# Four mixer layers (RWKV, gated linear attention, convolution, pooling) with feed-forward blocks

A Trainium2 kernel in Tile, and a series of changes to it. Each change is traced through the code, then its result is given.

The kernel carries 264 columns, 256 of a sequence and 8 of single decode steps, through a resident activation tile `hT` of eight 128-partition blocks; each layer runs a mixer and then a feed-forward block. Large projections split both operands into a high and a low part and accumulate three matmuls per block in PSUM banks, of which the tag `acc` has 3 and the tag `ps` has 5. Elementwise work is spread over VectorE, ScalarE and GpSimd by per-site strings such as `RWKV_ENGINES`, and plan strings interleave the steps of the generators. Many large SBUF tiles share the tag `slab` and many small ones the tag `t`. Semaphores follow from the tracked reads and writes of each tile, and `queue_after` adds issue-order edges where the activation table or a queue needs one.

## The inputs

The reference program's inputs, by name, type and shape:

~~~text
x_prompt: float32 [1, 256, 1024]
x_sample: float32 [8, 1, 1024]
state_rwkv_wkv: float32 [1, 8, 16, 64, 64]
state_rwkv_shift: float32 [1, 8, 1024]
state_gla: float32 [1, 8, 4, 128, 256]
state_conv: float32 [1, 8, 2, 1024]
state_pool: float32 [1, 8, 15, 1024]
norm_mix: float32 [4, 1024]
norm_ffn: float32 [4, 1024]
norm_final: float32 [1024]
ffn_up: float32 [4, 1024, 4096]
ffn_down: float32 [4, 4096, 1024]
rwkv_mu: float32 [1, 6, 1024]
rwkv_w_rkv: float32 [1, 3, 1024, 1024]
rwkv_w0: float32 [1, 1024]
rwkv_w1: float32 [1, 1024, 64]
rwkv_w2: float32 [1, 64, 1024]
rwkv_a0: float32 [1, 1024]
rwkv_a1: float32 [1, 1024, 64]
rwkv_a2: float32 [1, 64, 1024]
rwkv_g1: float32 [1, 1024, 160]
rwkv_g2: float32 [1, 160, 1024]
rwkv_k_k: float32 [1, 1024]
rwkv_k_a: float32 [1, 1024]
rwkv_r_k: float32 [1, 16, 64]
rwkv_ln_w: float32 [1, 1024]
rwkv_ln_b: float32 [1, 1024]
rwkv_wo: float32 [1, 1024, 1024]
gla_w_in: float32 [1, 1024, 3088]
gla_w_gk2: float32 [1, 16, 512]
gla_b_gk: float32 [1, 512]
gla_norm: float32 [1, 256]
gla_wo: float32 [1, 1024, 1024]
conv_w_in: float32 [1, 1024, 3072]
conv_w: float32 [1, 3, 1024]
conv_wo: float32 [1, 1024, 1024]
pool_w: float32 [1, 4, 256, 256]
pool_scale: float32 [1, 1024]
~~~

## The kernel

This version passes the check below. Parts that the changes do not touch are left out, as marked.

~~~python
from contextlib import ExitStack
import numpy as np
import concourse.bass as bass
import concourse.tile as tile
from concourse import mybir
F32 = mybir.dt.float32
F32R = mybir.dt.float32r
AF = mybir.ActivationFunctionType
ALU = mybir.AluOpType
AX = mybir.AxisListType
PSUM = bass.MemoryType.PSUM
NT = 264
NP = 256
NS = 8
D = 1024
PARAMS = ["mix0", "mix1", "mix2", "mix3", "ffn0", "ffn1", "ffn2", "ffn3", "final",
          "cw0", "cw1", "cw2", "pscale", "gnorm",
          "mu0", "mu1", "mu2", "mu3", "mu4", "mu5", "w0", "a0", "kk", "ka", "rk", "lnw", "lnb"]
PIX = {n: i for i, n in enumerate(PARAMS)}
LEVELS = [64, 32, 16, 8, 4, 2, 1]
CONSTS = ["ones", "eye"]
GCONSTS = [f"gl{b}" for b in LEVELS] + ["gstrict", "gincl", "eye16"]
RCONSTS = ["blk", "cen", "rmask", "rsel"]
CIX = {n: i for i, n in enumerate(CONSTS + GCONSTS + RCONSTS)}
def make_consts():
    c = np.zeros((128, len(CIX), 128), np.float32)
    i = np.arange(128)
    tau, t = i[:, None], i[None, :]
# ... lines 29 to 38 left out
    c[:, CIX["cen"]] = np.eye(128) - same / 64.0
    c[:, CIX["rsel"]] = t % 16 == t // 16 * 2 + tau // 64
    c[:, CIX["rmask"]] = np.where(t < 64, tau % 64 < t % 64, tau % 64 <= t % 64)
    c[:, CIX["gincl"]] = (tau <= t) / 16.0
    return c
def make_spread():
    h, m, f = np.arange(16)[:, None, None], np.arange(8)[None, :, None], np.arange(128)[None, None, :]
    return (h == m * 2 + f // 64).astype(np.float32)
def make_masks():
    m = np.zeros((128, len(LEVELS) + 1, 128), np.float32)
    i = np.arange(128)
    s, t = i[:, None], i[None, :]
    for n, b in enumerate(LEVELS):
        m[:, n] = (s // (2 * b) == t // (2 * b)) & (s % (2 * b) < b) & (t % (2 * b) >= b)
    m[:, len(LEVELS)] = s == t
    return m
def make_band():
    b = np.zeros((128, 4, 384), np.float64)
    s, t = np.arange(128)[:, None], np.arange(256)[None, :]
    for gi in range(4):
# ... lines 59 to 62 left out
class K:
    def __init__(self, ctx, tc, I, O, first):
        self.tc, self.nc, self.I, self.O = tc, tc.nc, I, O
        nc = self.nc
        def pool(name, bufs, **kw):
            return ctx.enter_context(tc.tile_pool(name=name, bufs=bufs, **kw))
# ... lines 69 to 78 left out
        self.prm = self.cp.tile([128, len(PARAMS), 8], F32, name="prm")
        self.cst = self.cp.tile([128, 2, 128], F32, name="cst")
        nc.gpsimd.memset(self.cst[:, 0, :], 1.0)
        self.zero = self.cp.tile([128, 24], F32, name="zero")
        nc.vector.memset(self.zero, 0.0)
        self.cix = {"zero": self.zero, "ones": self.cst[:, 0, :], "eye": self.cst[:, 1, :]}
        self.hT = self.res.tile([128, 8, NT], F32, name="hT")
# ... lines 86 to 92 left out
        self.eps6 = self.cp.tile([128, 1], F32, name="eps6")
        nc.vector.memset(self.eps6, 1e-6)
        self.eps5 = self.cp.tile([128, 1], F32, name="eps5")
        nc.vector.memset(self.eps5, 1e-5)
        self.epsg = self.cp.tile([128, 1], F32, name="epsg")
        nc.vector.memset(self.epsg, 64e-5)
    def C(self, name):
        return self.cix[name]
    def phase_consts(self, names, after=None):
        t = self.php.tile([128, len(GCONSTS), 128], F32, name="ph", tag="ph")
        i = CIX[names[0]]
        self.load(t[:, 0:len(names)], self.I["cst"][:, i:i + len(names)], after)
        self.cix.update({n: t[:, j, :] for j, n in enumerate(names)})
        return t
    def P(self, name, m):
        i = PIX[name]
        return self.prm[:, i, m:m + 1]
    def slab(self, shape, name, dt=F32):
        return self.slabp.tile(shape, dt, name=name, tag="slab")
    def t(self, name, shape=None, dt=F32, bufs=None):
        return self.tmp.tile(shape or [128, NT], dt, name=name, tag="t")
    def bank(self, name="ps", tag="ps"):
        return self.ps.tile([128, 512], F32, name=name, tag=tag, bufs={"acc": 3, "ps": 5}[tag])
    def load(self, out, src, after=None):
        i = self.nc.sync.dma_start(out, src)
        if after is not None:
            self.queue_after(i, after)
        return i
    def queue_after(self, i, after):
        self.tc.add_manual_dep(i.ins, after.ins.name,
                               mybir.DependencyInfo(mybir.DependencyClass.NoSync, mybir.DependencyReason.DATA),
                               reason="issue order")
        return i
    def act_set(self, name, after=()):
        i = self.nc.scalar.preload_act_table_set(name)
        for x in after:
            self.queue_after(i, x)
        return i
    def on(self, site, i):
        e = self.engines[site][i] if site in self.engines else site
        return {"A": self.nc.scalar, "V": self.nc.vector, "G": self.nc.gpsimd}[e]
# ... lines 134 to 144 left out
    def tt(self, site, i, out, x, y, op):
        return self.on(site, i).tensor_tensor(out, x, y, op=op)
    def new_x(self):
        h = [self.slab([128, 4, NT], "xh", F32R) for _ in range(2)]
        l = [self.slab([128, 4, NT], "xl", F32R) for _ in range(2)]
        return h, l
    @staticmethod
    def at(x, m):
        return x[m // 4][:, m % 4, :]
    def split(self, X, m, x, site=("A", "V"), i=0):
        h, l = self.at(X[0], m), self.at(X[1], m)
        self.put(site[0], i, h, x)
        self.tt(site[1], i, l, x, h.bitcast(F32), ALU.subtract)
    def store(self, dst, src):
        self.nc.gpsimd.dma_start(dst, src)
    def wload(self, src, shape, site=("A", "V"), i=0):
        return self.wsplit(self.wraw(src, shape), shape, site=site, i=i)
    def wraw(self, src, shape):
        w = self.wr.tile(shape, F32, name="wraw", tag="wraw")
        self.nc.sync.dma_start(w, src)
        return w
    def wsplit(self, w, shape, place=None, site=("A", "V"), i=0):
        h, l = [place(shape, n, F32R) if place else self.wh.tile(shape, F32R, name=n, tag=n) for n in ("whi", "wlo")]
        self.put(site[0], i, h, w)
        self.tt(site[1], i, l, w, h.bitcast(F32), ALU.subtract)
        return h, l
    def mm3(self, acc, h, l, xh, xl, first, last):
        mm = self.nc.tensor.matmul
        mm(acc, h, xh, start=first, stop=False)
        mm(acc, h, xl, start=False, stop=False)
        mm(acc, l, xh, start=False, stop=last)
    def mm3x(self, acc, xh, xl, h, l, first, last):
        mm = self.nc.tensor.matmul
        mm(acc, xh, h, start=first, stop=False)
        mm(acc, xh, l, start=False, stop=False)
        mm(acc, xl, h, start=False, stop=last)
    def proj_pair(self, W, c0, X, evac):
        for _ in self.proj_steps(W, c0, X, evac):
            pass
# ... lines 184 to 199 left out
            def load(kc):
                return self.wload(W[kc * 256:(kc + 1) * 256, half * 512:(half + 1) * 512]
                                  .rearrange("(k p) c -> p k c", p=128), [128, 2, 512])
            def some(kc, w, mi):
                for kk in range(2):
                    k = kc * 2 + kk
                    cs = slice(mi * 128, (mi + 1) * 128)
                    self.mm3(accs[mi][:, :NT], w[0][:, kk, cs], w[1][:, kk, cs], self.at(X[0], k), self.at(X[1], k),
                             k == 0, k == nk - 1)
# ... lines 209 to 233 left out
    def ss_new(self):
        return []
# ... lines 236 to 265 left out
                nc.tensor.matmul(pp[:, NT + t:NT + t + 1], x[:, t * 128:(t + 1) * 128], self.C("ones")[:, 0:1], start=f, stop=l)
        r, c, q = [self.slab([128, n], x) if cols else self.t(x) for x in ("rstd", "rsc", "rsq")]
        self.rs_ins = self.rsq(r, pp, 1.0 / 1024, self.eps6, 1e-6, c, q)
        return r
    def resid(self, m, acc):
        return self.nc.vector.tensor_tensor(self.hT[:, m, :], acc, self.hT[:, m, :], op=ALU.add)
    def ffn(self, li, ss, X, next_prep, between):
        nc = self.nc
        rs = self.rstd(ss)
        up, down = self.I["ffn_up"][li], self.I["ffn_down"][li]
        sh = [self.slab([128, 4, NT], "sh", F32R) for _ in range(8)]
        sl = [self.slab([128, 4, NT], "sl", F32R) for _ in range(8)]
        for pr in range(16):
            if pr > 0:
                next(self.later, None)
            def evac(mi, acc, pr=pr):
                m = pr * 2 + mi
                t = self.t("ft")
                nc.vector.scalar_tensor_tensor(t, acc, 0.0, rs, op0=ALU.max, op1=ALU.mult)
                h, l = sh[m // 4][:, m % 4, :], sl[m // 4][:, m % 4, :]
                nc.scalar.activation(h, t, AF.Square)
                s = self.t("fs")
                nc.gpsimd.tensor_tensor(s, t, t, op=ALU.mult)
                nc.vector.tensor_tensor(l, s, h.bitcast(F32), op=ALU.subtract)
            self.proj_pair(up, pr * 256, X, evac)
        def evac2(m, acc):
            self.resid(m, acc)
            next_prep(m)
        self.wo_proj(down, (sh, sl), 32, evac2, between)
    def mixer_out(self, W, li, Y, between=iter(())):
        ss, X = self.ss_new(), self.new_x()
        def evac(m, acc):
            self.resid(m, acc)
            self.norm_prep(m, ss, f"ffn{li}", X)
        self.wo_proj(W, Y, 8, evac, between, True)
        return ss, X
RWKV_ENGINES = {
    "u": "VV", "du": "VG", "mix0": "VAGVVAVV", "mix2": "VVVVVVVG", "mix3": "VVVVVVVV", "mix5": "VVVAGAVV", "hi0":
    "VVVGVVGA", "lo0": "VGVGGGVV", "hi2": "AVVVVVVA", "lo2": "GGGGGGGV", "hi3": "AAVGVGGA", "lo3": "GVGVGVVV",
    "whk": "AAAVVVAA", "wlk": "VGVVGGVV", "whv": "VVVVVVVA", "wlv": "GGVGVGVG", "whr": "AVAVAAVA", "wlr":
    "GVVGGGGG", "kk": "AAAVVAAV", "ka": "VGVAAVGG", "dcl": "GV", "vec": "GAGGGAGV", "ak": "GVVVVVGG", "ak1":
    "GAGVAVGG", "bb": "VGGGVVVV", "bk": "VVVVVGVG", "xd": "VVAVAVAAAAAAAVAV", "xt": "VAVAAAAAAAAVAAVA", "mt":
    "AAVAGAAV", "mq": "AAVAVVAA", "v": "AVVVAVVV", "vec4": "AVVVAVGV", "rb": "AGAGGVVAAAAAAGGA", "vec5": "AVVAAAAV",
    "bd": "AAAVAGAVAVGGAAAAAAVGAAVAAAAGAAAA", "bt": "AAAAAAVA", "gT": "AVAAAAAV", "gq": "VAVAVV", "gg":
    "VGVGVVVVVGVV", "gb": "VVVGVGGGVVGG", "gh": "VVVGVGGVVVVG", "gl": "GVGGVGVVVVGV", "vr": "AA", "dT": "GGVGGGVG",
    "dr": "VVVVVVVV", "xv": "AVAAAAAAVVAVAVVVAAVA", "us": "AAVVAAAA", "sd": "GGGVGGVGGGVGGGGG", "sa":
    "AVAVAAAAAAAAAAAV", "ys": "VVVVAVAAVAAVAAAA",
}
RWKV_PLAN = """
G R X h X X e X x0 R l0 X x1 X z z h x2 X h X z h a z z h a h a a x3 x4 k0 h a a k0 a a h z z z R t k0 d5 d4 d2
k0 d3 k1 R d6 k1 d1 k1 R k1 k2 K0 d0 V V R k2 R V k2 R V k2 V d7 k3 V V V K0 v0 K0 v0 v0 I0 k3 k3 k3 v0 K1 v1 I0
v1 v1 K1 I0 v1 K1 v2 v2 w00 v2 I1 v2 v3 I1 v3 v3 r0 v3 r0 I1 w01 w10 r0 y0 r0 s b1 b0 r1 r1 T100 T000 s r1 r1
w11 r2 r2 s b3 r2 g3 r2 r3 b2 r3 T001 s r3 T101 b4 g2 s r3 b7 g4 b5 T010 g7 s l1 s D0 D1 b6 T011 g0 T110 y1 l2
g6 s S00 S01 S01 S00 w21 S01 T111 g1 l3 O0 w30 S00 S11 w20 O0 S10 D0 w31 S11 S10 S11 S21 D2 D2 D3 D3 O1 w41 S10
w40 S21 S20 S20 S20 S21 O2 O2 S31 D1 S30 S30 g5 S31 O1 S31 N0 S30 N0 Y P n O3 O3 N1 N1 N0 N1 N1 N2 N2 N2 N0 N2
"""
def rwkv_early(k):
    nc = k.nc
    hw, hg1, g1b, gb = k.t("hw"), k.t("hg1"), k.slab([128, 8, 128], "g1b"), k.slab([128, 1024], "gb")
    for x in (hw, hg1, g1b, gb):
        nc.vector.memset(x, 0.0)
    k.zeroed = hw, hg1, g1b, gb
    st = k.res.tile([128, 8, NS], F32, name="shst")
    k.load(st, k.I["shiftT"])
    mu = k.prm[:, PIX["mu1"]:PIX["mu4"] + 1:3, :].rearrange("p i m -> p m i").unsqueeze(3).to_broadcast([128, 8, 2, 64])
    wm, wd = k.slab([128, 8, 2, 64], "wam"), k.slab([128, 8, 2, 64], "wad")
    tbl = k.act_set("natural_log_exp_and_others")
    mm, V, G, A = nc.tensor.matmul, nc.vector, nc.gpsimd, nc.scalar
    warm = k.bank()
    for i in range(14):
        mm(warm[:, 0:128], k.C("ones"), k.C("ones"), start=True, stop=True)
    x, sq = [[k.slab([128, 4, NT], n) for _ in range(2)] for n in ("xg", "sq0")]
    def part(t, a):
        return t[a // 2][:, a % 2 * 2:a % 2 * 2 + 2, :]
    for a in range(4):
        h = k.hT[:, 2 * a:2 * a + 2, :]
        k.queue_after(A.activation(part(sq, a), h, AF.Square), tbl)
        g = k.prm[:, PIX["mix0"], 2 * a:2 * a + 2].unsqueeze(2).to_broadcast([128, 2, NT])
        G.tensor_tensor(part(x, a), h, g, op=ALU.mult)
        if a % 2:
            V.tensor_tensor(part(sq, a - 1), part(sq, a - 1), part(sq, a), op=ALU.add)
    tot = V.tensor_tensor(part(sq, 0), part(sq, 0), part(sq, 2), op=ALU.add)
    k.queue_after(V.tensor_tensor(wm, k.wa, mu, op=ALU.mult), tot)
    V.tensor_tensor(wd, k.wa, wm, op=ALU.subtract)
    pp = k.bank("pss")[:, :NT]
    for i in range(2):
        tot = mm(pp, k.C("ones"), sq[0][:, i], start=(i == 0), stop=(i == 1))
    rs, t0, t1 = k.t("rs0"), k.t("lo0"), k.t("lo1")
    k.rsq(rs, pp, 1.0 / 1024, k.eps6, 1e-6, k.t("rsc"), k.t("rsq"))
    k.act_set("sigmoid_and_others", [k.exp_ins])
    acc = [k.bank("acc", "acc") for _ in range(2)]
    for i, w, y, n in ((1, wm, x, slice(0, NP)), (1, wm, None, slice(NP, NT)), (0, wd, x, slice(0, NT))):
        for m in range(8):
            p = mm(acc[i][:, n], w[:, m].rearrange("p i c -> p (i c)"), k.at(y, m)[:, n] if y else st[:, m],
                   start=(m == 0), stop=(m == 7))
            k.queue_after(p, tot)
    V.tensor_tensor(t1[:, 0:NP], acc[1][:, 0:NP], rs[:, 0:NP], op=ALU.mult)
    return rs, (x, st, t0, t1, acc)
def rwkv_low(rs, t0, t1, acc, V):
    V.tensor_tensor(t0, acc[0][:, :NT], rs, op=ALU.mult)
    V.tensor_tensor(t0[:, 1:NP], t0[:, 1:NP], t1[:, 0:NP - 1], op=ALU.add)
    V.tensor_tensor(t0[:, NP:], t0[:, NP:], acc[1][:, NP:NT], op=ALU.add)
    return t0
def rwkv_layer(k, rs, X):
    nc, I, O = k.nc, k.I, k.O
    mm, tr = nc.tensor.matmul, nc.tensor.transpose
    V, G, A = nc.vector, nc.gpsimd, nc.scalar
    eye = k.C("eye")
    LO, HI = slice(0, 64), slice(64, 128)
    OWN, OTH = (LO, HI), (HI, LO)
    at = k.at
    def two(name):
        return [k.slab([128, 4, NT], name) for _ in range(2)]
    def chunks(x):
        return x[:, :, :NP].rearrange("p m (c t) -> p m c t", c=4)
    xg, st, *low = X
    hw, hg1, g1b, gb = k.zeroed
    fresh = k.t("fresh")
    G.memset(fresh, 1.0)
    G.memset(fresh[:, 0:NP:64], 0.0)
    G.memset(fresh[:, NP:], 0.0)
    wa2 = k.slab([128, 1024], "wa2")
    k.load(wa2[0:64, :], I["rwkv_w2"])
    k.load(wa2[64:128, :], I["rwkv_a2"])
    ka1 = k.res.tile([128, 8], F32, name="ka1")
    V.tensor_scalar(ka1, k.prm[:, PIX["ka"], :], -1.0, 1.0, op0=ALU.mult, op1=ALU.add)
    u, du = two("u"), two("du")
    so = k.res.tile([128, 8, 1 + NS], F32, name="shso")
    for a in range(2):
        k.tt("u", a, u[a], xg[a], rs.unsqueeze(1).to_broadcast([128, 4, NT]), ALU.mult)
    for a in range(2):
        U, W = u[a], du[a]
        k.tt("du", a, W[:, :, 1:NP], U[:, :, 0:NP - 1], U[:, :, 1:NP], ALU.subtract)
        G.tensor_scalar(W[:, :, 0:1], U[:, :, 0:1], -1.0, None, op0=ALU.mult)
        G.tensor_tensor(W[:, :, NP:], st[:, 4 * a:4 * a + 4, :], U[:, :, NP:], op=ALU.subtract)
        G.tensor_copy(so[:, 4 * a:4 * a + 4, :], U[:, :, NP - 1:])
    k.store(O["shiftT"], so)
    k.phase_consts(RCONSTS)
    def mixed(j, m, x):
        if k.on(f"mix{j}", m) is V:
            V.scalar_tensor_tensor(x, at(du, m), k.P(f"mu{j}", m), at(u, m), op0=ALU.mult, op1=ALU.add)
            return
        k.put(f"mix{j}", m, x, at(du, m), k.P(f"mu{j}", m))
        G.tensor_tensor(x, x, at(u, m), op=ALU.add)
    def xsplit(j, X):
        X.extend(k.new_x())
        for m in range(8):
            x = k.t("lx")
            mixed(j, m, x)
            k.split(X, m, x, (f"hi{j}", f"lo{j}"), m)
            yield
    sw, sig = two("sw"), []
    def decay_low():
        low[:] = [rwkv_low(rs, *low, V)]
        sig.append(A.activation(hw[LO, :], low[0][LO, :], AF.Tanh))
        G.memset(low[0][LO, :], 0.0)
    def decay_logs():
        for m in range(8):
            acc = k.bank()[:, :NT]
            mm(acc, wa2[:, m * 128:(m + 1) * 128], hw, start=True, stop=True)
            sig.append(A.activation(at(sw, m), acc, AF.Sigmoid, bias=k.P("w0", m)))
            yield
    aT = two("aT")
    def rates():
        for m in range(8):
            acc = k.bank()[:, :NT]
            mm(acc, wa2[:, m * 128:(m + 1) * 128], low[0], start=True, stop=True)
            sig.append(A.activation(at(aT, m), acc, AF.Sigmoid, bias=k.P("a0", m)))
            yield
    Xk, Xv, Xr = [], [], []
    g1a = k.slab([128, 8, 128], "g1a")
    g1v = I["rwkv_g1"].rearrange("(k p) c -> p k c", p=128)
    k.load(g1a, g1v[:, :, 0:128])
    k.load(g1b[:, :, 32:64], g1v[:, :, 128:160])
    hg0 = k.t("hg0")
    tbl = []
    def gate_in():
        acc0, acc1 = k.bank(), k.bank()
        for m in range(8):
            x = k.t("lx")
            mixed(5, m, x)
            mm(acc0[:, :NT], g1a[:, m, :], x, start=(m == 0), stop=(m == 7))
            mm(acc1[:, :NT], g1b[:, m, :], x, start=(m == 0), stop=(m == 7))
            if m < 7:
                yield
        sig.append(A.activation(hg0, acc0[:, :NT], AF.Sigmoid))
        sig.append(A.activation(hg1[32:64], acc1[32:64, :NT], AF.Sigmoid))
        yield
    def table():
        tbl.append(k.act_set("natural_log_exp_and_others", sig))
    vec = k.res.tile([128, 6, 8, NS], F32, name="vec", tag="big0")
    dcl = k.res.tile([128, 8, 4], F32, name="dcl")
    BK, AKa, AR = [[[None] * 2 for _ in range(2)] for _ in range(3)]
    BT = BK
    Xd, Xt = k.slab([128, 8, 4, 32], "Xd"), k.slab([128, 8, 4, 32], "Xt")
    kk0, k2, Dc, Di = two("kk0"), two("k2"), two("Dc"), two("Di")
    step = -float(np.exp(-0.5))
    def decays(m):
        x = at(sw, m)
        V.tensor_tensor_scan(x, fresh, x, 0.0, op0=ALU.mult, op1=ALU.add)
        k.queue_after(A.activation(at(Dc, m), x, AF.Exp, scale=step), tbl[0])
        k.queue_after(A.activation(at(Di, m)[:, :NP], x[:, :NP], AF.Exp, scale=-step), tbl[0])
    def ev_k(m, acc):
        k.put("kk", m, at(kk0, m), acc, k.P("kk", m))
        t = k.t("kt")
        k.put("ka", m, t, at(aT, m), k.P("ka", m), ka1[:, m:m + 1])
        V.tensor_tensor(at(k2, m), acc, t, op=ALU.mult)
    def flat(x):
        return x.rearrange("p m t -> p (m t)")
    sel = k.C("rsel").rearrange("p (m h) -> p m h", m=8)
    spread = gb[0:16].rearrange("h (m f) -> h m f", m=8)
    k.load(spread, I["spread"])
    k.load(gb[32:64], I["rwkv_g2"][128:160])
    def keys(a):
        kk, sq = kk0[a], k.slab([128, 4, NT], "ksq")
        A.activation(sq, kk, AF.Square)
        yield
        p, x, c = k.bank("pss")[0:8, :NT], k.t("kx", [8, NT]), k.t("kc", [8, NT])
        for mi in range(4):
            mm(p, sel[:, mi, 0:8], sq[:, mi], start=(mi == 0), stop=(mi == 3))
        V.tensor_scalar(x, p, 1e-24, 2.0 ** 20, op0=ALU.max, op1=ALU.mult)
        A.activation(c, x, AF.Ln)
        A.activation(c, c, AF.Exp, scale=-0.5)
        V.scalar_tensor_tensor(x, x, -0.5, c, op0=ALU.mult, op1=ALU.mult)
        V.tensor_tensor(x, x, c, op=ALU.mult)
        V.scalar_tensor_tensor(c, x, 1.5, c, op0=ALU.add, op1=ALU.mult)
        yield
        for mi in range(4):
            p = k.bank("pkk")[:, :NT]
            mm(p, spread[0:8, mi], c, start=True, stop=True)
            V.scalar_tensor_tensor(kk[:, mi], kk[:, mi], 2.0 ** 10, p, op0=ALU.mult, op1=ALU.mult)
        V.scalar_tensor_tensor(flat(aT[a]), flat(aT[a]), -1.0, flat(kk), op0=ALU.mult, op1=ALU.mult)
        hs = slice(4 * a, 4 * a + 4)
        k.put("dcl", a, dcl[:, hs, :], chunks(Dc[a])[:, :, :, 63])
        for i, x in enumerate((kk, Dc[a], aT[a], k2[a])):
            k.put("vec", a * 4 + i, vec[:, i, hs, :], x[:, :, NP:])
        yield
    def inner(a):
        kkc, Dcc, Dic, bc, k2c = [chunks(x) for x in (kk0[a], Dc[a], Di[a], aT[a], k2[a])]
        for cp in range(2):
            cs = slice(2 * cp, 2 * cp + 2)
            bk = BK[a][cp] = k.slab([128, 4, 2, 2, 64], "BK")
            ak = AKa[a][cp] = k.slab([128, 2, 4, 2, 64], "AKa")
            for par in range(2):
                o = OWN[par]
                G.memset(ak[OTH[par], par], 0.0)
                n = a * 4 + cp * 2 + par
                k.tt("ak", n, ak[o, par, :, :, 1:64], kkc[o, :, cs, 1:64], Dcc[o, :, cs, 0:63], ALU.mult)
                k.put("ak1", n, ak[o, par, :, :, 0:1], kkc[o, :, cs, 0:1])
                k.tt("bb", n, bk[o, :, :, par, :], bc[o, :, cs], Dic[o, :, cs], ALU.mult)
                k.tt("bk", n, bk[o, :, :, 1 - par, :], k2c[o, :, cs], Dic[o, :, cs], ALU.mult)
            yield
            for mp in range(2):
                ms = slice(a * 4 + mp * 2, a * 4 + mp * 2 + 2)
                p = k.bank("pA")
                for mi in range(2):
                    for cc in range(2):
                        col = (mi * 2 + cc) * 128
                        mm(p[:, col:col + 128].rearrange("p (h t) -> p h t", h=2),
                           bk[:, mp * 2 + mi, cc].rearrange("p i t -> p (i t)"), ak[:, :, mp * 2 + mi, cc, :],
                           start=True, stop=True)
                pv = p.rearrange("p (m c h t) -> p h m c t", m=2, c=2, h=2)
                for par in range(2):
                    o, q = OWN[par], OTH[par]
                    n = a * 8 + cp * 4 + mp * 2 + par
                    k.put("xd", n, Xd[o, ms, cs, :], pv[o, par, :, :, 0:32])
                    k.put("xt", n, Xt[o, ms, cs, :], pv[o, par, :, :, 32:64])
                    V.tensor_tensor(ak[q, par, mp * 2:mp * 2 + 2].rearrange("p m c t -> p (m c) t"),
# ... lines 534 to 536 left out
    MT = [k.slab([128, 16, 64], "MT") for _ in range(2)]
    def solve():
# ... lines 539 to 543 left out
        Z = k.slab([128, 32, 32], "Zs")
# ... lines 545 to 578 left out
    def ev_v(m, acc):
        k.put("v", m, at(vT, m), acc)
        k.put("vec4", m, vec[:, 4, m, :], at(vT, m)[:, NP:])
# ... lines 582 to 620 left out
    def gate_load():
        k.load(g2a, I["rwkv_g2"][0:128])
    def gate(m):
        pg, ms = k.bank("pg")[:, :NT], slice(m * 128, (m + 1) * 128)
        mm(pg, g2a[:, ms], hg0, start=True, stop=False)
        mm(pg, gb[:, ms], hg1, start=False, stop=True)
        V.scalar_tensor_tensor(at(bg, m), at(bg, m), k.P("lnb", m), pg, op0=ALU.add, op1=ALU.mult)
        k.put("gT", m, at(gT, m), pg, k.P("lnw", m))
    Y = k.new_x()
    GROUPS = (((0, 128),), ((128, 64), (NP, NS)), ((192, 64),))
    ys = {}
    def y_tile(g, a):
        if (g, a) not in ys:
            ys[g, a] = k.slab([128, 4, sum(n for _, n in GROUPS[g])], "ya")
        return ys[g, a]
    def gnorm(g):
# ... lines 637 to 644 left out
        for m in range(8):
            mm(pv, sel[:, m], at(q, m), start=(m == 0), stop=(m == 7))
        r, x, c = [k.t(nm, [16, n]) for nm in ("gnr", "gnx", "gnc")]
        k.rsq(r, pv, 1.0 / 64, k.epsg[0:16], 64e-5, c, x)
        yield
        for a in range(2):
# ... lines 651 to 656 left out
            for i, (lo, w) in enumerate(GROUPS[g]):
                xv, cs, j = q[a][:, :, at0:at0 + w], slice(lo, lo + w), g * 4 + a * 2 + i
                k.tt("gg", j, xv, xv, gT[a][:, :, cs], ALU.mult)
                k.tt("gb", j, xv, xv, bg[a][:, :, cs], ALU.add)
                h, l = Y[0][a][:, :, cs], Y[1][a][:, :, cs]
                k.put("gh", j, h, xv)
# ... lines 663 to 665 left out
    vt = k.res.tile([128, 9, 64], F32, name="vt", tag="big1")
    br = k.res.tile([128, 2], F32, name="br")
# ... lines 668 to 685 left out
    def kb(i):
        return vt[:, i, :].unsqueeze(1).to_broadcast([128, 16, 64])
    def vb(x):
        return x.unsqueeze(2).to_broadcast([128, 16, 64])
    def decode_load(qv):
        wS[qv] = k.slab([128, 16, 64], "wS")
        for h2 in range(2):
            k.load(wS[qv][OWN[h2]].rearrange("p v k -> p (v k)"), Ssrc[h2][:, :, qv * 1024:(qv + 1) * 1024])
    def decode(qv):
        S, vs = wS[qv], slice(qv * 16, (qv + 1) * 16)
        for n, (i, out) in enumerate(((0, sav), (6, ysm))):
            T = k.slab([128, 16, 64], "wT")
            k.tt("dT", qv * 2 + n, T, S, kb(i), ALU.mult)
            k.on("dr", qv * 2 + n).tensor_reduce(out[:, vs], T, axis=AX.X, op=ALU.add)
            yield
    def decode_out():
        V.scalar_tensor_tensor(ysm, sav, br[:, 0:1], ysm, op0=ALU.mult, op1=ALU.add)
        V.scalar_tensor_tensor(ysm, vt[:, 4], br[:, 1:2], ysm, op0=ALU.mult, op1=ALU.add)
    def decode_update(qv):
        decode_load(qv)
        yield
        S, vs, T = wS[qv], slice(qv * 16, (qv + 1) * 16), [k.slab([128, 16, 64], "wT") for _ in range(2)]
        G.tensor_tensor(S, S, kb(1), op=ALU.mult)
        G.tensor_tensor(T[0], vb(vt[:, 4, vs]), kb(3), op=ALU.mult)
        V.tensor_tensor(T[1], vb(sav[:, vs]), kb(2), op=ALU.mult)
        G.tensor_tensor(T[0], T[0], T[1], op=ALU.add)
        V.tensor_tensor(S, S, T[0], op=ALU.add)
# ... lines 713 to 722 left out
    XV = [[None, None] for _ in range(5)]
    def new_xv(c):
        for par in range(2):
            XV[c][par] = k.slab([128, 8, 2, 64], "XV")
            if c == 0:
                G.memset(XV[0][par][OWN[par], :, 0, :], 0.0)
    def values(w, a):
        p = k.bank("pvt")
        for mi in range(4):
            v, cs = vT[a][:, mi, :], slice(mi * 128, (mi + 1) * 128)
            if w == 0:
                mm(p[HI, cs], v[:, 0:64], eye, start=True, stop=True)
            elif w == 4:
                tr(p[LO, cs], v[:, 192:256], eye)
            else:
                tr(p[:, cs], v[:, (w - 1) * 64:(w + 1) * 64], eye)
# ... lines 739 to 791 left out
    def state_out():
        for par in range(2):
            k.store(O["wkv_p"][OWN[par]], XV[4][par][OWN[par], :, 0, :])
    def pair(n, X, pr, evac):
        return k.proj_steps(I["rwkv_w" + n], pr * 256, tuple(X), lambda mi, acc: evac(pr * 2 + mi, acc),
                            ("wh" + n, "wl" + n), 2 * pr)
# ... lines 798 to 805 left out
GLA_ENGINES = {
# ... lines 807 to 811 left out
GLA_PLAN = [
# ... lines 813 to 847 left out
def gla_layer(k, ss, X):
    nc, I, O = k.nc, k.I, k.O
    W = I["gla_w_in"]
    mm, tr = nc.tensor.matmul, nc.tensor.transpose
    V, G, A = nc.vector, nc.gpsimd, nc.scalar
# ... lines 853 to 855 left out
    ST = slice(NP, NT)
    qT, kT = k.slab([128, 4, NT], "qT"), k.slab([128, 4, NT], "kT")
    vT = [k.slab([128, 4, NT], "vT") for _ in range(2)]
    def q_pair(pr):
        def ev(mi, acc):
            V.scalar_tensor_tensor(qT[:, pr * 2 + mi, :], acc, 128 ** -0.5, rs, op0=ALU.mult, op1=ALU.mult)
        return k.proj_steps(W, pr * 256, X, ev, ("gwh", "gwl"), 0 + 2 * pr)
    def k_pair(pr):
        def ev(mi, acc):
            V.tensor_tensor(kT[:, pr * 2 + mi, :], acc, rs, op=ALU.mult)
        return k.proj_steps(W, 512 + pr * 256, X, ev, ("gwh", "gwl"), 4 + 2 * pr)
    def v_pair(pr):
        def ev(mi, acc):
            m = pr * 2 + mi
            V.tensor_tensor(vT[m // 4][:, m % 4, :], acc, rs, op=ALU.mult)
        return k.proj_steps(W, 1024 + pr * 256, X, ev, ("gwh", "gwl"), 8 + 2 * pr)
# ... lines 872 to 875 left out
        def ev(mi, acc):
            m = pr * 2 + mi
            V.tensor_tensor(gs[m // 4][:, m % 4, :], acc, rs, op=ALU.mult)
# ... lines 879 to 882 left out
    def gate_in():
        V.memset(ga, 1.0)
        acc = k.bank("gl")[:, :NT]
        for kk in range(8):
            for i in range(2):
                mm(acc[0:32], wgl[:, kk, :], k.at(X[i], kk), start=(kk == 0 and i == 0), stop=(kk == 7 and i == 1))
        V.tensor_tensor(ga[0:32, :], acc[0:32, :], rs[0:32, :], op=ALU.mult)
# ... lines 890 to 902 left out
    XS = k.slab([128, 2, 4, 128], "gXS")
    XC = k.slab([128, 2, 4, 128], "gXC")
    EX, ZQ = [[], []], [[], []]
# ... lines 906 to 918 left out
    def keyed(t, hd):
        ex, tok = EX[t][hd], slice(t * 128, (t + 1) * 128)
        k.tt("ek", t * 4 + hd, ex, ex, kT[:, hd, tok].unsqueeze(1).to_broadcast([128, 7, 128]), ALU.mult)
    def from_start():
        p = k.bank("gE2")
        for hd in range(4):
            mm(p[:, hd * 128:(hd + 1) * 128], lsf[:, 1, hd * 128:(hd + 1) * 128], k.C("gincl"), start=True, stop=True)
        A.activation(XC[:, 0], p, AF.Exp)
# ... lines 927 to 945 left out
    KT = k.slab([128, 2, 4, 128], "gKT")
    def across():
        V.tensor_tensor(XC[:, 1], XC[:, 0], qT[:, :, 128:256], op=ALU.mult)
        for t in range(2):
            k.tt("xs", t, XS[:, t], XS[:, t], kT[:, :, t * 128:(t + 1) * 128], ALU.mult)
    def across2():
        p = k.bank("gA")
        for hd in range(4):
            mm(p[:, hd * 128:(hd + 1) * 128], XS[:, 0, hd, :], XC[:, 1, hd, :], start=True, stop=True)
        k.put("ax", 0, att[0][:, :, 128:256], p.rearrange("p (h t) -> p h t", h=4))
        V.tensor_tensor(XS[:, 0], XS[:, 0], XC[:, 0, :, 127:128].to_broadcast([128, 4, 128]), op=ALU.mult)
    def keys_out(t):
        p = k.bank("gKT")
        for hd in range(4):
            tr(p[:, hd * 128:(hd + 1) * 128], XS[:, t, hd, :], eye)
        k.put("kt", t, KT[:, t], p)
    Vt = [k.slab([128, 1024], f"gV{t}") for t in range(2)]
    def values(pr):
        p = k.bank("gVt")
        for t in range(2):
            for mi in range(2):
                m = pr * 2 + mi
                tr(p[:, (t * 2 + mi) * 128:(t * 2 + mi + 1) * 128], vT[m // 4][:, m % 4, t * 128:(t + 1) * 128], eye)
        for t in range(2):
            k.put("vt", pr * 2 + t, Vt[t][:, pr * 256:(pr + 1) * 256], p[:, t * 256:(t + 1) * 256])
    oT = [k.slab([128, 4, NT], "goT") for _ in range(2)]
    def out(hd):
        p = k.bank("go")
        for vt in range(2):
            vc = slice(hd * 256 + vt * 128, hd * 256 + (vt + 1) * 128)
            o = p[:, vt * 256:(vt + 1) * 256]
            mm(o, Vt[0][:, vc], att[0][:, hd, :], start=True, stop=False)
            mm(o[:, 128:256], Vt[1][:, vc], att[1][:, hd, :], start=False, stop=True)
        k.put("ot", hd, oT[hd // 2][:, (hd % 2) * 2:(hd % 2) * 2 + 2, 0:NP], p.rearrange("p (v t) -> p v t", v=2))
    def state(hp):
        p = k.bank("gS")
        for h2 in range(2):
            hd = hp * 2 + h2
            for t in range(2):
                mm(p[:, h2 * 256:(h2 + 1) * 256], KT[:, t, hd, :], Vt[t][:, hd * 256:(hd + 1) * 256],
                   start=(t == 0), stop=(t == 1))
        sp = k.slab([128, 2, 256], "gSp")
        k.put("sp", hp, sp, p)
        k.store(O["gla_p"][hp * 2:hp * 2 + 2].rearrange("h k v -> k h v"), sp)
    e = k.res.tile([128, 4, NS], F32, name="gdec")
    pick = k.res.tile([128, NS], F32, name="gpick")
    G.memset(pick, 0.0)
    qk = k.res.tile([128, 4, NS], F32, name="gqk")
    sv = k.res.tile([128, 4, 2, NS], F32, name="gsv")
    qz = k.slab([128, 4 * NS, 32], "gqz", F32R)
    G.tensor_copy(qz, k.C("zero")[:, 0:1].unsqueeze(2).to_broadcast([128, 4 * NS, 32]))
    def decode_gate():
        p = k.bank("gdp")
        for hd in range(4):
            mm(p[:, hd * NS:(hd + 1) * NS], lss[0:NS, hd * 128:(hd + 1) * 128], k.C("eye16")[0:NS, 0:NS], start=True, stop=True)
        i = A.activation(e, p[:, 0:4 * NS], AF.Exp)
        k.queue_after(G.tensor_tensor(pick[0:24], eye[0:24, 0:8], eye[0:24, 8:16], op=ALU.add), i)
        G.tensor_tensor(pick[0:24], pick[0:24], eye[0:24, 16:24], op=ALU.add)
        qe, qp = k.t("gqe", [128, 4, NS]), qz.rearrange("p (h b) j -> p h (b j)", h=4)
        h, l = [qp[:, :, i * NS:256:33] for i in range(2)]
        G.tensor_tensor(qe, qT[:, :, ST], e, op=ALU.mult)
        A.copy(h, qe)
        G.tensor_tensor(l, qe, h.bitcast(F32), op=ALU.subtract)
    ks, vs = k.slab([128, 512], "gks", F32R), k.slab([128, 1024], "gvs", F32R)
    def zeros(x):
        G.tensor_copy(x, k.C("zero")[:, 0:1].to_broadcast([128, x.shape[1]]))
    st = k.slab([128, 12, 24], "gst", F32R)
    def decode_keys():
        zeros(ks)
        x = k.t("gqkx", [128, 4, NS])
        V.tensor_tensor(x, qT[:, :, ST], kT[:, :, ST], op=ALU.mult)
        A.copy(st[:, 0:4, 0:8], kT[:, :, ST])
        A.copy(st[:, 0:4, 8:16], kT[:, :, ST])
        V.tensor_tensor(st[:, 0:4, 16:24], kT[:, :, ST], st[:, 0:4, 0:8].bitcast(F32), op=ALU.subtract)
        p = k.bank("gks")
        mm(p[:, 0:32], k.C("ones"), x.rearrange("p h b -> p (h b)"), start=True, stop=True)
        A.copy(qk, p[:, 0:32].rearrange("p (h b) -> p h b", h=4))
        p = k.bank("gks")
        for hd in range(4):
            tr(p[0:24, hd * 128:(hd + 1) * 128], st[:, hd, :].bitcast(F32), eye)
        A.copy(ks[0:24], p[0:24, :])
    def decode_values(a):
        s, v = st[:, 4 + 4 * a:8 + 4 * a, :], vT[a][:, :, ST]
        if a == 0:
            zeros(vs)
        A.copy(s[:, :, 0:8], v)
        A.copy(s[:, :, 16:24], v)
        V.tensor_tensor(s[:, :, 8:16], v, s[:, :, 0:8].bitcast(F32), op=ALU.subtract)
        G.tensor_tensor(sv[:, 2 * a:2 * a + 2], v.rearrange("p (h v) b -> p h v b", v=2),
                        qk[:, 2 * a:2 * a + 2].unsqueeze(2).to_broadcast([128, 2, 2, NS]), op=ALU.mult)
        p = k.bank("gvs")
        for m in range(4):
            tr(p[0:24, m * 128:(m + 1) * 128], s[:, m, :].bitcast(F32), eye)
        A.copy(vs[0:24, a * 512:(a + 1) * 512], p[0:24, :])
    S, Sp = {}, {}
    def of(g, h):
        return g // 4, g % 4 * 2 + h
    def decode_load(g):
        S[g] = k.slab([128, 2, 2, 256], "gSs")
        k.load(S[g], I["state_gla"][g])
    def decode_split(g, h):
        Sp[g, h] = x = k.slab([128, 2, 2, 256], "gSq", F32R)
        k.put("sh", g * 2 + h, x[:, 0], S[g][:, h])
        k.tt("sl", g * 2 + h, x[:, 1], S[g][:, h], x[:, 0].bitcast(F32), ALU.subtract)
    def decode_update(g, h):
        hp, b = of(g, h)
        km, p = k.t("gkm", [128, 256], F32R), k.bank("gkv")
        k.put("km", g * 2 + h, km, ks[:, hp * 256:hp * 256 + 256].bitcast(F32), pick[:, b:b + 1])
        for i in range(2):
            mm(p[:, i * 256:(i + 1) * 256], km[:, i * 128:(i + 1) * 128], vs[:, (hp * 2 + i) * 256:(hp * 2 + i + 1) * 256],
               start=True, stop=True)
        for i in range(2):
            V.scalar_tensor_tensor(S[g][:, h, i], S[g][:, h, i], e[:, hp * 2 + i, b:b + 1], p[:, i * 256:(i + 1) * 256],
                                   op0=ALU.mult, op1=ALU.add)
        if h == 1:
            k.store(O["gla_s"][g], S[g])
    po, met, sd, od = {}, [0, 0], {}, []
    def decode_out(g, h):
        hp, b = of(g, h)
        if hp not in po:
            po[hp] = k.bank("gos")
        for h2 in range(2):
            for i in range(2):
                met[hp] += 1
                mm(po[hp][0:32, h2 * 256:(h2 + 1) * 256], qz[:, (hp * 2 + h2) * NS + b, :], Sp[g, h][:, i, h2, :],
                   start=(met[hp] == 1), stop=(met[hp] == 32))
    def decode_done0(hp):
        for h2 in range(2):
            sd[hp * 2 + h2] = x = k.t("gos", [16, 256])
            A.copy(x, po[hp][0:16, h2 * 256:(h2 + 1) * 256])
    def decode_done1():
        p, o = k.bank("gos"), k.t("gos1", [128, 4, 2, NS])
        pv = p[:, 0:64].rearrange("p (h v b) -> p h v b", h=4, v=2)
        for hd in range(4):
            for vt in range(2):
                mm(pv[:, hd, vt], sd[hd][:, vt * 128:(vt + 1) * 128], k.C("eye16")[0:16, 96:104], start=True, stop=True)
        V.tensor_tensor(o, pv, sv, op=ALU.add)
        sq = k.t("gos2", [128, 4, 2, NS])
        A.activation(sq, o, AF.Square)
        od.extend([o, sq])
    def decode_done2():
        p, (o, sq) = k.bank("gos"), od
        for vt in range(2):
# ... lines 1089 to 1097 left out
    def norm0(hd):
        nq[hd] = k.slab([128, 2, NP], "gsq")
        A.activation(nq[hd], oT[hd // 2][:, (hd % 2) * 2:(hd % 2) * 2 + 2, 0:NP], AF.Square)
        k.tt("nq", hd, nq[hd][:, 0], nq[hd][:, 0], nq[hd][:, 1], ALU.add)
# ... lines 1102 to 1109 left out
    Y = k.new_x()
# ... lines 1111 to 1118 left out
    def gate_out(m):
        last.append(gated(m))
        if len(last) == 8:
            k.act_set("natural_log_exp_and_others", after=last)
# ... lines 1123 to 1126 left out
    def do(names):
        for n in names.split():
            work[n[0]](*[int(i) for i in n[1:]])
# ... lines 1130 to 1136 left out
def conv_layer(k, ss, X):
    nc, I, O = k.nc, k.I, k.O
    rs = k.rstd(ss)
    st = k.res.tile([128, 8, 2, NS], F32, name="convst")
    k.load(st, I["convT"], k.rs_ins)
    so = k.res.tile([128, 8, 2 + 2 * NS], F32, name="convso")
    Y = k.new_x()
    W = I["conv_w_in"]
    for pr in range(4):
        t1, zc, cc = {}, {}, {}
        def ev_c(mi, acc):
            t1[mi] = k.t("cv1")
            nc.vector.tensor_tensor(t1[mi], acc, rs, op=ALU.mult)
# ... lines 1150 to 1166 left out
        def ev_b(mi, acc):
            t3 = k.t("cv2")
            nc.vector.tensor_tensor(t3, acc, rs, op=ALU.mult)
            y = k.t("cvy")
            nc.gpsimd.tensor_tensor(y, t3, cc[mi], op=ALU.mult)
            k.split(Y, pr * 2 + mi, y)
# ... lines 1173 to 1177 left out
def pool_early(k):
# ... lines 1179 to 1191 left out
    hist = k.res.tile([128, 8, NS], F32, name="poolhist")
# ... lines 1193 to 1206 left out
    fold = k.res.tile([40, 4, NS], F32, name="poolfold")
# ... lines 1208 to 1211 left out
def pool_layer(k, ss, X):
# ... lines 1213 to 1215 left out
    h0 = k.res.tile([128, 8, 15 + NS], F32, name="poolh", tag="big0")
# ... lines 1217 to 1254 left out
    u = k.res.tile([128, 8, 15 + NS], F32, name="poolu", tag="big1")
# ... lines 1256 to 1261 left out
def final_prep(k, m, ss, y):
    k.ss_add(ss, m, k.hT[:, m, :])
    k.nc.scalar.activation(k.at(y, m), k.hT[:, m, :], AF.Copy, scale=k.P("final", m))
# ... lines 1265 to 1271 left out
EARLY = {1: gla_early, 3: pool_early}
LAYERS = {0: rwkv_layer, 1: gla_layer, 2: conv_layer, 3: pool_layer}
def build(ctx, tc, I, O, layers=(0, 1, 2, 3)):
# ... lines 1275 to 1277 left out
    def prep(li):
        if li in (1, 2, 3):
            return lambda m: k.norm_prep(m, ss, f"mix{li}", X)
        return lambda m: final_prep(k, m, ss, X)
# ... lines 1282 to 1285 left out
    else:
        k.act_set("natural_log_exp_and_others")
        X = k.new_x() if layers[0] in (1, 2, 3) else None
        for m in range(8):
            prep(layers[0])(m)
    for n, li in enumerate(layers):
# ... lines 1292 to 1294 left out
        X = k.new_x() if nxt else [k.slab([128, 4, NT], "yg") for _ in range(2)]
        k.ffn(li, ss_f, X_f, prep(nxt), EARLY[nxt](k) if nxt in EARLY else iter(()))
    final(k, ss, X)
def _fm(a):
    return np.ascontiguousarray(a.reshape(a.shape[0], 8, 128).transpose(2, 1, 0))
def _un(a):
    return np.ascontiguousarray(a.transpose(2, 1, 0)).reshape(a.shape[2], 1024)
def layout(x):
    x = {n: np.asarray(v) for n, v in x.items()}
    I = {}
# ... lines 1305 to 1309 left out
    rows["gnorm"] = np.tile(x["gla_norm"][0], 4)
# ... lines 1311 to 1337 left out
OUTS = {"yT": (128, 8, NT), "convT": (128, 8, 18), "poolP": (128, 8, 15), "poolS": (128, 8, 15, NS),
# ... lines 1339 to 1354 left out
def kernel(**inputs):
    import concourse.bacc as _bacc
    from concourse.bass_utils import run_bass_kernel_spmd as _run
    I = layout(inputs)
    nc = _bacc.Bacc("TRN2", target_bir_lowering=False, num_devices=1)
    arrays, ins = {}, {}
    for name, a in I.items():
        arrays[f"in_{name}"] = a
        ins[name] = nc.dram_tensor(f"in_{name}", a.shape, mybir.dt.from_np(a.dtype), kind="ExternalInput").ap()
    outs = {name: nc.dram_tensor(f"out_{name}", shape, F32, kind="ExternalOutput").ap() for name, shape in OUTS.items()}
# ... lines 1365 to 1371 left out
~~~

## The check

Each version is built for the chip and then run in the instruction-level simulator with its race detector on. The run must end, and the outputs must be finite and agree with the reference within bounds. A version can fail by a data race (a PSUM bank conflict among them), a semaphore race, a deadlock, NaN or inf, wrong values, a read of memory that it has not written, or a refusal by the build. The simulator fills memory that was never written with NaN and refuses most reads of bytes that still belong to an earlier tile. Tile gives a tile its slot at its first write; tiles of one tag take their slots in the order in which the code first writes them, while other ready work may be reordered; a deadlock over slots is found when the kernel is built.

## Change 1, to the kernel above

~~~diff
--- before.py
+++ after.py
@@ -321,10 +321,6 @@
 """
 def rwkv_early(k):
     nc = k.nc
-    hw, hg1, g1b, gb = k.t("hw"), k.t("hg1"), k.slab([128, 8, 128], "g1b"), k.slab([128, 1024], "gb")
-    for x in (hw, hg1, g1b, gb):
-        nc.vector.memset(x, 0.0)
-    k.zeroed = hw, hg1, g1b, gb
     st = k.res.tile([128, 8, NS], F32, name="shst")
     k.load(st, k.I["shiftT"])
     mu = k.prm[:, PIX["mu1"]:PIX["mu4"] + 1:3, :].rearrange("p i m -> p m i").unsqueeze(3).to_broadcast([128, 8, 2, 64])
@@ -379,7 +375,8 @@
     def chunks(x):
         return x[:, :, :NP].rearrange("p m (c t) -> p m c t", c=4)
     xg, st, *low = X
-    hw, hg1, g1b, gb = k.zeroed
+    hw = k.t("hw")
+    G.memset(hw[HI, :], 0.0)
     fresh = k.t("fresh")
     G.memset(fresh, 1.0)
     G.memset(fresh[:, 0:NP:64], 0.0)
@@ -433,11 +430,13 @@
             sig.append(A.activation(at(aT, m), acc, AF.Sigmoid, bias=k.P("a0", m)))
             yield
     Xk, Xv, Xr = [], [], []
-    g1a = k.slab([128, 8, 128], "g1a")
+    g1a, g1b = k.slab([128, 8, 128], "g1a"), k.slab([128, 8, 128], "g1b")
+    G.memset(g1b, 0.0)
     g1v = I["rwkv_g1"].rearrange("(k p) c -> p k c", p=128)
     k.load(g1a, g1v[:, :, 0:128])
     k.load(g1b[:, :, 32:64], g1v[:, :, 128:160])
-    hg0 = k.t("hg0")
+    hg0, hg1 = k.t("hg0"), k.t("hg1")
+    G.memset(hg1, 0.0)
     tbl = []
     def gate_in():
         acc0, acc1 = k.bank(), k.bank()
@@ -472,7 +471,8 @@
         V.tensor_tensor(at(k2, m), acc, t, op=ALU.mult)
     def flat(x):
         return x.rearrange("p m t -> p (m t)")
-    sel = k.C("rsel").rearrange("p (m h) -> p m h", m=8)
+    sel, gb = k.C("rsel").rearrange("p (m h) -> p m h", m=8), k.slab([128, 1024], "gb")
+    G.memset(gb, 0.0)
     spread = gb[0:16].rearrange("h (m f) -> h m f", m=8)
     k.load(spread, I["spread"])
     k.load(gb[32:64], I["rwkv_g2"][128:160])
~~~

The change moves the allocation and zeroing of `hw`, `hg1`, `g1b` and `gb` from `rwkv_early` into `rwkv_layer`, puts the memsets on GpSimd, and clears only `hw[HI, :]` of `hw`. Two things are to be checked: whether the `t` and `slab` tags can supply slots in the new order of first writes, and whether every element of the four tiles that a matmul reads is written first.

Under `t`, the printed first writes up to the last moved tile are now the scratch tiles `rsc` and `rsq`, `rs0`, `lo1`, `hw`, `fresh`, `hg1`. Before, `hw` and `hg1` led and `fresh` came seventh: the same seven tiles. Under `slab` they are two `sq0`, two `xg`, `wam`, `wad`, `wa2`, two `u`, two `du`, `g1b`, `g1a`, `gb`: the same fourteen, with `g1b` and `gb` formerly in front. The readers in `rwkv_early` that free `sq0`, `wam` and `wad` touch no moved tile, and the memsets read nothing. Tiles in between have fewer holders ahead of them, and after `gb` the sequence is unchanged.

`G.memset(hw[HI, :], 0.0)` covers partitions 64 to 127 and the `AF.Tanh` activation writes `hw[LO, :]`, so the 128-row matmul in `decay_logs` finds all rows written. `g1b`, `hg1` and `gb` are cleared whole. The loads into `g1b[:, :, 32:64]`, `gb[0:16]` and `gb[32:64]` and the sigmoid into `hg1[32:64]` overwrite cleared bytes, so they wait for the memsets. In `gate`, the `spread` rows 0 to 15 of `gb` meet zero rows of `hg1`.

Verdict: it passes the check.

Result: the version passed the check.

## Change 2, to the kernel above

~~~diff
--- before.py
+++ after.py
@@ -422,14 +422,14 @@
     def decay_logs():
         for m in range(8):
             acc = k.bank()[:, :NT]
-            mm(acc, wa2[:, m * 128:(m + 1) * 128], hw, start=True, stop=True)
+            mm(acc, wa2[LO, m * 128:(m + 1) * 128], hw[LO, :], start=True, stop=True)
             sig.append(A.activation(at(sw, m), acc, AF.Sigmoid, bias=k.P("w0", m)))
             yield
     aT = two("aT")
     def rates():
         for m in range(8):
             acc = k.bank()[:, :NT]
-            mm(acc, wa2[:, m * 128:(m + 1) * 128], low[0], start=True, stop=True)
+            mm(acc, wa2[HI, m * 128:(m + 1) * 128], low[0][HI, :], start=True, stop=True)
             sig.append(A.activation(at(aT, m), acc, AF.Sigmoid, bias=k.P("a0", m)))
             yield
     Xk, Xv, Xr = [], [], []
~~~

The change narrows the matmuls in `decay_logs` to the `LO` partitions of `wa2` and `hw`, and those in `rates` to the `HI` partitions of `wa2` and `low[0]`. Two things are to be checked: whether each half carries every nonzero term of its former 128-row sum, and whether matmuls on the two row groups always write to different PSUM banks while both are in flight.

`rwkv_early` clears all of `hw`, and `decay_low` writes only the rows `hw[LO, :]` of it, so the former matmul in `decay_logs` multiplied `wa2[64:128, :]` by zeros. `decay_low` also clears `low[0][LO, :]` after the tanh has read it, so the former matmul in `rates` multiplied `wa2[0:64, :]` by zeros. The `LO` half, 64 rows of `rwkv_w2`, and the `HI` half, 64 rows of `rwkv_a2`, therefore carry every nonzero term. Both operands of each matmul start at the same partition, 0 or 64.

Each step takes its own `k.bank()`, a `[128, 512]` fp32 tile of 2 KiB per partition, which is one whole bank; the tag `ps` has 5. The Trainium skill's page "PSUM — Partial Sum Buffer" forbids two row tiles to write one bank and quadrant at once. Live tiles lie in different banks. A bank passes to a later tile only after its holder's last access, here the `AF.Sigmoid` activation, which itself waits for the matmul. So a matmul of the other row group into that bank starts after the earlier one has completed, and each sum is a group of one, with `start=True, stop=True`.

Verdict: it passes the check.

Result: the version passed the check.

## Change 3, on top of change 1

~~~diff
--- before.py
+++ after.py
@@ -415,11 +415,10 @@
     def decay_low():
         low[:] = [rwkv_low(rs, *low, V)]
         sig.append(A.activation(hw[LO, :], low[0][LO, :], AF.Tanh))
-        G.memset(low[0][LO, :], 0.0)
     def decay_logs():
         for m in range(8):
             acc = k.bank()[:, :NT]
-            mm(acc, wa2[:, m * 128:(m + 1) * 128], hw, start=True, stop=True)
+            mm(acc, wa2[LO, m * 128:(m + 1) * 128], hw[LO, :], start=True, stop=True)
             sig.append(A.activation(at(sw, m), acc, AF.Sigmoid, bias=k.P("w0", m)))
             yield
     aT = two("aT")
~~~

The change narrows the matmul in `decay_logs` to the `LO` partitions of `wa2` and `hw`, and removes the memset of `low[0][LO, :]` from `decay_low`. Two things are to be checked: whether the `LO` rows supply the whole sum that `decay_logs` needs, and whether the matmul in `rates` over `wa2` and `low[0]` sums only the terms of `rwkv_a2`.

`wa2[0:64, :]` is loaded from `rwkv_w2` and `wa2[64:128, :]` from `rwkv_a2`. The `LO` rows of `hw` receive the tanh, while `G.memset(hw[HI, :], 0.0)` keeps the others at zero. The narrowed matmul in `decay_logs` therefore loses only 64 zero terms, and `sw` is unchanged.

`rwkv_low` writes all 128 partitions of `t0`, which becomes `low[0]`: its `LO` rows are the input of the tanh, its `HI` rows the input for the rates. The matmul in `rates` is still `mm(acc, wa2[:, m * 128:(m + 1) * 128], low[0], start=True, stop=True)`, a sum over 128 rows. In the version it starts from, `G.memset(low[0][LO, :], 0.0)` made the first 64 terms zero. Now the activation leaves `low[0][LO, :]` as it was, and each of the eight blocks adds the product of `rwkv_w2` with the decay's values before tanh to the `rwkv_a2` product.

Everything read is written and finite, and no order is lost. But `AF.Sigmoid` with bias `a0` receives the wrong sum, so `aT` is wrong, and `ev_k` and `keys` carry it into the keys and the state.

Verdict: it gives wrong values.

Result: the version gave wrong values.

~~~text
output 0 (1, 256, 1024): relative error 6.249e-01 (under 2e-2 is asked for); farthest at (0, 21, 411): -1.4347940683364868 for 2.6843814849853516
output 1 (8, 1, 1024): relative error 5.588e-01 (under 2e-2 is asked for); farthest at (3, 0, 808): -1.6021912097930908 for 1.4859986305236816
output 2 (1, 1, 16, 64, 64): relative error 8.489e-01 (under 2e-2 is asked for); farthest at (0, 0, 4, 53, 17): 8.544628143310547 for -0.11031126230955124
output 3 (1, 8, 16, 64, 64): relative error 6.542e-01 (under 2e-2 is asked for); farthest at (0, 2, 6, 26, 60): -0.5842878818511963 for -4.351171970367432
output 4 (1, 1, 1024): relative error 7.919e-08 (under 2e-2 is asked for); farthest at (0, 0, 28): -2.4650895595550537 for -2.465090036392212
[cut]
~~~
